# A change to a kernel

A Trainium2 kernel in Tile. Each change is traced through the code before it is run; then its result is given, and at the end why.

## The inputs

From the reference program:

~~~python
D_MODEL = 1024
BATCH = 1
SEQ = 1024
DEPTH = 1
DEC_BATCH = 8
DEC_SEQ = 1
PAST_LEN = 1024
PAGE_SIZE = 128
MLA_HEADS = 8
Q_LORA = 384
KV_LORA = 256
NOPE_DIM = 64
ROPE_DIM = 32
V_DIM = 64
ROPE_THETA = 10000.0
Q_BLOCK = 128
M_HEADS = 4
M_DIM = 128
CHUNK = 128
MLA_WIDTH = MLA_HEADS * V_DIM
MLSTM_WIDTH = M_HEADS * M_DIM
MIX_WIDTH = MLA_WIDTH + MLSTM_WIDTH
D_FF = 2816
PLE_DIM = 256
EPS = 1e-6
OFF_KV = Q_LORA
OFF_KR = OFF_KV + KV_LORA
OFF_MQ = OFF_KR + ROPE_DIM
OFF_MK = OFF_MQ + MLSTM_WIDTH
OFF_MV = OFF_MK + MLSTM_WIDTH
OFF_MO = OFF_MV + MLSTM_WIDTH
OFF_MI = OFF_MO + MLSTM_WIDTH
OFF_MF = OFF_MI + M_HEADS
IN_COLS = OFF_MF + M_HEADS
kernel_name = "hymba_mla_mlstm_macaron_step"
_first_inputs = setup_inputs
_narrow_inputs = setup_inputs
~~~

The reference program's inputs, by name, type and shape:

~~~text
x_prompt: float32 [1, 1024, 1024]
x_sample: float32 [8, 1, 1024]
p_prompt: float32 [1, 1, 1024, 256]
p_sample: float32 [1, 8, 1, 256]
cache_ckv: float32 [1, 80, 128, 256]
cache_krope: float32 [1, 80, 128, 32]
state_C: float32 [1, 8, 4, 128, 128]
state_n: float32 [1, 8, 4, 128]
state_m: float32 [1, 8, 4]
page_table: int32 [8, 8]
g_ff1: float32 [1, 1024]
w_ff1_gate: float32 [1, 1024, 2816]
w_ff1_up: float32 [1, 1024, 2816]
w_ff1_down: float32 [1, 2816, 1024]
g_mix: float32 [1, 1024]
w_in: float32 [1, 1024, 2728]
g_q: float32 [1, 384]
w_uq: float32 [1, 384, 768]
g_kv: float32 [1, 256]
w_uk: float32 [1, 256, 512]
w_uv: float32 [1, 256, 512]
b_gate_i: float32 [1, 4]
b_gate_f: float32 [1, 4]
g_attn_out: float32 [1, 512]
g_mlstm_out: float32 [1, 4, 128]
w_out: float32 [1, 1024, 1024]
g_ff2: float32 [1, 1024]
w_ff2_gate: float32 [1, 1024, 2816]
w_ff2_up: float32 [1, 1024, 2816]
w_ff2_down: float32 [1, 2816, 1024]
g_ple: float32 [1, 1024]
w_ple_gate: float32 [1, 1024, 1024]
w_ple_proj: float32 [1, 256, 1024]
g_final: float32 [1024]
~~~

## The kernel

This version passes the check below. Parts that the changes do not touch are left out, as marked.

~~~python
import heapq
from contextlib import ExitStack
import concourse.bass as bass
from concourse import mybir
from concourse._compat import with_exitstack
F32 = mybir.dt.float32
F32R = mybir.dt.float32r
I32 = mybir.dt.int32
AF = mybir.ActivationFunctionType
ALU = mybir.AluOpType
AX = mybir.AxisListType
PSUM = bass.MemoryType.PSUM
D = 1024
S = 1024
NB_S = 8
T = S + NB_S
G = 3
N = T // G
GS = [slice(g * N, (g + 1) * N) for g in range(G)]
# ... lines 20 to 26 stand in the diff
NC = S // CH
N_PAGES = 8
PAGE = 128
KV = 256
QL = 384
EPS = 1e-6
NEG = -1.0e30
RSQ = AF.Abs_reciprocal_sqrt
POOL_ADDS = 5
POOL_LO = 5
NBIG = 43
# ... lines 38 to 45 stand in the diff
LOOK = 3
LAT_FIN = 12.0
EARLY = 3
LIFT_POOL = (0, 2, 4)
WARM = 14
ACT_NORM = (1, 3, 5)
SKEW = 3
# ... lines 53 to 56 left out
MID2 = (0, 1)
# ... lines 58 to 64 left out
LAT_W = 12.0
# ... lines 66 to 72 left out
ML_GAP = 1
ML_E = 3.5
ML_E3 = 3.6
MIX_X = (2, 2)
MIX_M0 = (1, 4)
MIX_N0 = (0, 0)
# ... lines 79 to 85 stand in the diff
G_FF1, G_MIX, G_FF2, G_PLE, G_FIN, G_Q, G_KV, G_AT, G_ML = 0, 8, 16, 24, 32, 40, 43, 45, 49
class Emitter:
    def __init__(self):
        self.t = 0.0
        self.q = []
        self.n = 0
        self.gens = []
    def later(self, us, fn):
        heapq.heappush(self.q, (self.t + us, self.n, fn))
        self.n += 1
    def add(self, gen, every, delay=0.0):
        self.gens.append([gen, every, self.t + delay])
    def spend(self, us):
        self.t += us
        while self.q and self.q[0][0] <= self.t:
            heapq.heappop(self.q)[2]()
        for g in list(self.gens):
            while g[2] <= self.t:
                g[2] += g[1]
                if next(g[0], self) is self:
                    self.gens.remove(g)
                    break
    def finish(self, gen):
        for g in list(self.gens):
            if g[0] is gen:
                self.gens.remove(g)
        for _ in gen:
            pass
    def flush(self):
        while self.q:
            heapq.heappop(self.q)[2]()
@with_exitstack
def trunk(ctx: ExitStack, tc, I, O):
    nc = tc.nc
    pe, act, dve, pool, sp = nc.tensor, nc.scalar, nc.vector, nc.gpsimd, nc.sync
    em = Emitter()
# ... lines 122 to 132 left out
    def B(shape, dt=F32, p="b"):
        t = big.tile(shape, dt, tag="b", name=nm(p))
        return t
    def SC(n=N, dt=F32, rows=128, p="s"):
        t = scr.tile([rows, n], dt, tag="s", name=nm(p))
        return t
# ... lines 139 to 144 left out
    def PS(shape, p="ps"):
        t = psp.tile(shape, F32, tag="ps", name=nm(p))
        return t
# ... lines 148 to 152 left out
    def split(hi, lo, src, eng=None):
        act.copy(hi, src)
        if eng is pool:
            pool.tensor_tensor(out=lo, in0=src, in1=hi.bitcast(F32), op=ALU.subtract)
        else:
            dve.tensor_tensor(out=lo, in0=src, in1=hi.bitcast(F32), op=ALU.subtract)
    def loadw(ap, n, parts=1):
        raw = B([128, n * 128], F32, "wr")
        hi = B([128, n, 128], F32R, "wh")
        lo = B([128, n, 128], F32R, "wl")
        r3 = raw.rearrange("p (k f) -> p k f", k=n)
        m = n // parts
        for j in range(parts):
            sp.dma_start(out=raw[:, j * m * 128:(j + 1) * m * 128], in_=ap[:, j * m * 128:(j + 1) * m * 128])
            split(hi[:, j * m:(j + 1) * m, :], lo[:, j * m:(j + 1) * m, :], r3[:, j * m:(j + 1) * m, :])
        return hi, lo
    def mm3(ps, whi, wlo, xhi, xlo, first, last):
        pe.matmul(ps, whi, xhi, start=first, stop=False)
        pe.matmul(ps, whi, xlo, start=False, stop=False)
        pe.matmul(ps, wlo, xhi, start=False, stop=last)
    def mmk(ps, w, x, c):
        wh, wl = w
        n = len(x)
        for k in range(n):
            mm3(ps, wh[:, k, :], wl[:, k, :], x[k][0][:, c], x[k][1][:, c], k == 0, k == n - 1)
    class Acts:
        def __init__(self, p):
            self.p = p
            self.g = [None] * G
            self.last = None
        def alloc(self, g):
            if self.last is None:
                self.last = B([128, G, N], F32R, self.p)
            self.g[g] = [B([128, 3, N], F32R, self.p) for _ in range(5)]
        def at(self, k, lo, g):
            i = 2 * k + lo
            if i == 15:
                return self.last[:, g, :]
            return self.g[g][i // 3][:, i % 3, :]
        def outs(self, g, k0=0, n=KD):
            return [(self.at(k, 0, g), self.at(k, 1, g)) for k in range(k0, k0 + n)]
    def mmg(ps, w, x, g):
        wh, wl = w
        for k in range(KD):
            mm3(ps, wh[:, k, :], wl[:, k, :], x.at(k, 0, g), x.at(k, 1, g), k == 0, k == KD - 1)
    def newton(r, v, t):
        dve.scalar_tensor_tensor(out=t, in0=r, scalar=-0.5, in1=r, op0=ALU.mult, op1=ALU.mult)
        dve.tensor_tensor(out=t, in0=t, in1=v, op=ALU.mult)
        dve.scalar_tensor_tensor(out=r, in0=t, scalar=1.5, in1=r, op0=ALU.add, op1=ALU.mult)
    def rsqrt(v, n):
        r, t = TN([128, n], p="r"), TN([128, n], p="t")
# ... lines 204 to 216 stand in the diff
                pool.tensor_tensor(out=acc[0], in0=acc[0], in1=q, op=ALU.add)
            else:
                dve.tensor_tensor(out=acc[1], in0=acc[1], in1=q, op=ALU.add)
        if acc[1] is not None:
            dve.tensor_tensor(out=acc[0], in0=acc[0], in1=acc[1], op=ALU.add)
        return acc[0]
    def norm_r(acc, d, n, r=None):
        ps = PS([128, 512], "ns")[:, 0:n]
        pe.matmul(ps, ones, acc, start=True, stop=True)
        if r is None:
            r = SC(n, p="r")
        v, t = SC(n, p="v"), SC(n, p="t")
        act.activation(r, ps, RSQ, bias=epsc, scale=1.0 / d)
        dve.tensor_scalar(out=v, in0=ps, scalar1=1.0 / d, scalar2=EPS, op0=ALU.mult, op1=ALU.add)
        newton(r, v, t)
        return r
    def norm_b(acc, srcs, outs, g0, c, full=None):
        r = norm_r(acc, 128 * len(srcs), c.stop - c.start)
        for k, s in enumerate(srcs):
            if full is None:
                x = SC(N, p="xf")
            else:
                x = full[k][:, c]
            dve.scalar_tensor_tensor(out=x, in0=s[:, c], scalar=gc[:, g0 + k:g0 + k + 1], in1=r, op0=ALU.mult, op1=ALU.mult)
            if outs is not None:
                split(outs[k][0], outs[k][1], x, pool if k < POOL_LO else None)
    class Norm:
        def __init__(self, h, p, g0):
# ... lines 245 to 258 stand in the diff
            self.x.alloc(g)
            norm_b(self.acc.pop(g), self.h, self.x.outs(g), self.g0, GS[g])
    def pair(p):
        return (B([128, T], F32R, p + "h"), B([128, T], F32R, p + "l"))
    def units(n, early):
        out = []
        for g in range(G):
            out += [(i, g) for i in range(early)]
# ... lines 267 to 412 stand in the diff
    b32 = C([32, 2], name="b32")
    b4 = C([MH, 2], name="b4")
    def consts():
        for t, n in ((ident, "ident"), (mask_qk, "mask_qk"), (mask_st, "mask_st"), (dmask, "dmask"), (b32, "b32"), (b4, "b4")):
            sp.dma_start(out=t, in_=I[n])
# ... lines 418 to 429 stand in the diff
    def spill_h():
        for k in range(KD):
            sp.dma_start(out=hsp[k * 128:(k + 1) * 128, :], in_=h[k])
    zs = {}
    sq = C([128, 4, MH, NB_S], name="sq")
    heads = {}
    def head_evac(hd, i):
        def f(ps, c):
            if hd not in heads:
                heads[hd] = {}
            if i not in heads[hd]:
                heads[hd][i] = B([128, S], F32, "qkvo"[i] + "m")
            dst = heads[hd][i]
            n = min(c.stop, S) - c.start
            parts = [(dst[:, c.start:c.start + n], ps[:, 0:n])]
            if c.stop > S:
                parts.append((sq[:, i, hd, :], ps[:, n:n + NB_S]))
            for d, s in parts:
                if i == 1:
                    act.activation(d, s, AF.Copy, scale=KSCALE)
                elif i == 3:
                    act.activation(d, s, AF.Sigmoid)
                else:
                    dve.tensor_copy(d, s)
        return f
    def win_unit(i, g):
        for j in range(i, min(i + AHEAD_IN, 22)):
            if j not in win_w:
                load_in(j)
        ps = PS([128, N], "pz")
        mmg(ps, win_w[i], u, g)
        c = GS[g]
# ... lines 462 to 493 left out
    def gates():
# ... lines 495 to 497 left out
        for i in range(2):
            rows = slice(64 + 32 * i, 64 + 32 * i + MH)
# ... lines 500 to 549 left out
        gs = TN([MH, 2, NB_S], p="gs")
# ... lines 551 to 571 left out
        sp.dma_start(out=trig, in_=I["trig"])
# ... lines 573 to 583 left out
    def mlstm(hd):
        q, k, v, o = (heads[hd][i] for i in range(4))
        nmb = B([128, NC, CH], F32, "nmb")
        sp.dma_start(out=nmb, in_=md2[hd].partition_broadcast(128))
# ... lines 588 to 602 left out
        st = {}
# ... lines 604 to 647 left out
        for _ in range(1 + ML_GAP):
# ... lines 649 to 660 left out
        def store():
            sp.dma_start(out=O["C_p"][hd], in_=caug[:, 0:CH])
            sp.dma_start(out=O["n_p"][:, hd:hd + 1], in_=caug[:, CH:CH + 1])
            sp.dma_start(out=xd[hd], in_=x)
# ... lines 665 to 686 left out
        sp.dma_start(out=ct, in_=I["state_C"][:, :, hd, :].rearrange("b d e -> d b e"))
# ... lines 688 to 694 left out
        sp.dma_start(out=vsd[hd], in_=vs)
        vb = B([128, NB_S, 128], F32, "vb")
        sp.dma_start(out=vb, in_=vsd[hd].partition_broadcast(128))
# ... lines 698 to 712 left out
        sp.dma_start(out=O["C_s"][:, hd].rearrange("b d e -> d b e"), in_=ct)
        yield
    def mlstm_sample_out():
        sp.dma_start(out=O["n_s"], in_=nst)
# ... lines 717 to 719 left out
        pd = PS([128, n], "pd1")
        pe.matmul(pd, ones, qn, start=True, stop=True)
# ... lines 722 to 731 left out
        pe.matmul(pd2, ones, qn, start=True, stop=True)
# ... lines 733 to 735 left out
    us = units(22, EARLY)
# ... lines 737 to 770 left out
    sp.dma_start(out=cos4, in_=I["trig4"][0])
    sp.dma_start(out=sin4, in_=I["trig4"][1])
# ... lines 773 to 781 left out
    def load_q(i):
        raw = B([128, 2, 3 * 128], F32, "uq")
        sp.dma_start(out=raw, in_=I["w_uq"][2 * i:2 * i + 2].rearrange("m p f -> p m f"))
        hi, lo = (B([128, 2, 3, 128], F32R, "uqh") for _ in range(2))
# ... lines 786 to 788 left out
        def f():
            sp.dma_start(out=dst[rows, :], in_=qp[:, 0:S])
        em.later(6.0, f)
    def q_rope(r, w):
        qp = B([128, T], F32, "qr")
        for g in range(G):
            c = GS[g]
            p1, p2 = PS([128, N]), PS([128, N])
            mmk(p1, w[0], cq, c)
            mmk(p2, w[1], cq, c)
            qf, t2 = qp[:, c], SC(p="t2")
# ... lines 800 to 809 left out
        sp.dma_start(out=ukT, in_=I["w_ukT"][:, 2 * p:2 * p + 2, :])
# ... lines 811 to 832 left out
    def load_uk():
        wr = B([128, 4, 2 * 128], F32, "uk")
        sp.dma_start(out=wr, in_=I["w_uk"].rearrange("m p f -> p m f"))
        hi, lo = (B([128, 4, 2, 128], F32R, "ukh") for _ in range(2))
        split(hi, lo, wr.rearrange("p m (k f) -> p m k f", k=2))
        return hi, lo
    def load_uv():
        uvr = B([128, 2, 512], F32, "uvr")
        sp.dma_start(out=uvr, in_=I["w_uv"])
        hi, lo = (B([128, 2, 512], F32R, "uvh") for _ in range(2))
        split(hi, lo, uvr)
        return hi, lo
    def k_pair(p, w):
        for hf in range(2):
# ... lines 847 to 849 left out
            if hf == 0:
                kk = B([128, S], F32, "kk")
# ... lines 852 to 870 left out
        sp.dma_start(out=qp[0:64, :], in_=qnd[64 * hd:64 * hd + 64, :])
        sp.dma_start(out=kp[0:64, :], in_=kd[64 * hd:64 * hd + 64, :])
        sp.dma_start(out=qp[64:96, :], in_=qrd[32 * hd:32 * hd + 32, :])
# ... lines 874 to 913 left out
    def sample_attention():
        nk = C([96, 3, NB_S], name="nk")
        sp.dma_start(out=nk[:, 0, :], in_=cks[0:96, 0, :])
        sp.dma_start(out=nk[0:32, 1, :], in_=cks[96:128, 0, :])
        sp.dma_start(out=nk[32:96, 1, :], in_=cks[0:64, 1, :])
        sp.dma_start(out=nk[0:64, 2, :], in_=cks[64:128, 1, :])
# ... lines 920 to 926 left out
        sp.dma_start(out=uvr, in_=I["w_uv"])
# ... lines 928 to 944 left out
        nxt = load_t(0, 0)
        yield
        for bt in range(2):
            P = B([128, S], F32, "sP")
            for pp in range(4):
                kts = nxt
                nxt = load_t(bt, pp + 1) if pp < 3 else None
# ... lines 952 to 984 left out
            for i in range(2):
                ps = PS([128, 4, 128], "sT")
                for j in range(4):
                    pg = 4 * i + j
# ... lines 989 to 993 left out
            for pg in range(8):
# ... lines 995 to 997 left out
                elif pg == 6 and bt == 0:
                    nxt = load_t(1, 0)
# ... lines 1000 to 1063 left out
    def att_pv(hd, P, Q):
# ... lines 1065 to 1068 left out
        def tr(kb):
            j0 = max(0, kb - 4 * Q)
            ps = PS([128, 4, 128], "pT")
# ... lines 1072 to 1076 left out
            live = (slice(0, 4), slice(1, 4), slice(1, 4, 2), slice(1, 2))[j0]
            if kb % 2 == 0:
                dve.tensor_copy(px[:, live, :], ps[:, live, :])
            else:
                act.copy(px[:, live, :], ps[:, live, :])
            pxs[kb] = px
        for kb in range(SKEW):
            tr(kb)
            yield
        for kb in range(nkb):
            if kb + SKEW < nkb:
                tr(kb + SKEW)
            yield
            j0 = max(0, kb - 4 * Q)
            px = pxs.pop(kb)
            v = vtok[kb][:, 64 * hd:64 * hd + 64]
            for i, p0 in enumerate(PV_LIVE[j0]):
                if p0 < 2:
                    pe.matmul(po[64 * i:64 * i + 64, p0 * 128:256], v, px[:, 2 * i + p0:2 * i + 2, :].rearrange("p j q -> p (j q)"),
                              start=kb == 0, stop=kb == nkb - 1 - i)
            px = None
        r0 = 64 * (hd % 2)
        t = aT[hd // 2][r0:r0 + 64, 512 * Q:512 * Q + 512].rearrange("p (j q) -> p j q", j=4)
        act.copy(t[:, 0:4:3, :], po[0:64].rearrange("p (j q) -> p j q", j=2))
# ... lines 1101 to 1133 stand in the diff
        for hd in range(MH):
            x = B([128, NC, CH], F32, "xr")
            sp.dma_start(out=x, in_=xd[hd])
            xm.append(x)
    def mix_m(g):
        c0, c1 = g * N // CH, min((g + 1) * N - 1, S - 1) // CH + 1
        o = g * N - c0 * CH
        n = min((g + 1) * N, S) - g * N
        for hd in range(MH):
            gcol = gc[:, G_ML + hd:G_ML + hd + 1]
            ps = PS([128, 512], "hT")
            for c in range(c0, c1):
                pe.transpose(ps[:, (c - c0) * CH:(c - c0 + 1) * CH], xm[hd][:, c, :], ident)
            parts = [(ps[:, o:o + n], 0, n)]
            if g == G - 1:
                parts.append((xs[:, hd * NB_S:(hd + 1) * NB_S], n, N))
            for src, a, b in parts:
                hh, hl = mixin.at(4 + hd, 0, g)[:, a:b], mixin.at(4 + hd, 1, g)[:, a:b]
# ... lines 1152 to 1158 stand in the diff
        wo[m] = loadw(I["w_out"][m], KD)
        h.append(B([128, T], F32, "h2"))
        sp.dma_start(out=h[m], in_=hsp[m * 128:(m + 1) * 128, :])
    def out_unit(m, g):
        for j in range(m, min(m + AHEAD, KD)):
            if j not in wo:
                load_o(j)
        if g == 0:
            wh, wl = wo[m]
            pm, pa = PS([128, N], "wom"), PS([128, N], "woa")
            for ps, k0 in ((pm, 4), (pa, 0)):
                for k in range(k0, k0 + 4):
                    mm3(ps, wh[:, k, :], wl[:, k, :], mixin.at(k, 0, g), mixin.at(k, 1, g), k == k0, k == k0 + 3)
            t = SC(p="wt")
            dve.tensor_tensor(out=t, in0=pa, in1=accs[0], op=ALU.mult)
            dve.tensor_tensor(out=h[m][:, GS[g]], in0=pm, in1=h[m][:, GS[g]], op=ALU.add)
            (pool if m in WO_POOL else dve).tensor_tensor(out=h[m][:, GS[g]], in0=h[m][:, GS[g]], in1=t, op=ALU.add)
        else:
            ps = PS([128, N], "wo")
            mmg(ps, wo[m], mixin, g)
            dve.tensor_tensor(out=h[m][:, GS[g]], in0=ps, in1=h[m][:, GS[g]], op=ALU.add)
        if g == G - 1:
            wo[m] = None
        em.spend(3.5)
    items = [(hd, Q) for hd in range(HEADS) for Q in range(2)]
    Ps = {}
    def scores():
        for n, (hd, Q) in enumerate(items):
# ... lines 1187 to 1205 left out
    for _ in vs:
# ... lines 1207 to 1210 left out
    def at(left, i):
        if (left, i) == MIX_X:
            mix_x()
        if (left, i) == MIX_M0:
            mixin.alloc(0)
            mix_m(0)
        if (left, i) == MIX_N0:
            load_o(0)
            load_o(1)
            for k, (hi, lo) in enumerate(mixin.outs(0, 0, 4)):
                x = SC(p="xf")
                dve.tensor_scalar(out=x, in0=aT[k][:, GS[0]], scalar1=gc[:, G_AT + k:G_AT + k + 1], scalar2=None, op0=ALU.mult)
                split(hi, lo, x, pool if k < 2 else None)
            accs.append(norm_a(aT, GS[0]))
        if (left, i) == MIX_B0:
            accs[0] = norm_r(accs[0], 512, N)
        if (left, i) == MIX_M1:
            mixin.alloc(1)
            mix_m(1)
        if (left, i) in OUT_AT:
            out_unit(OUT_AT.index((left, i)), 0)
    accs = []
    for n, (hd, Q) in enumerate(items):
        pv = att_pv(hd, Ps.pop(n), Q)
        steps = SKEW + 1 + 4 * Q + 4
        left = len(items) - 1 - n
        for i, _ in enumerate(pv):
            em.spend(0.6)
            at(left, i)
            while done < 4 * (n + 1) + LEAD + 4 * (i + 1) / steps:
                next(sc)
                done += 1
    for g in em.gens:
        for _ in g[0]:
            pass
    em.gens = []
    em.flush()
    qps = kT = vtok = None
    mixin.alloc(2)
    for m in range(len(OUT_AT), KD):
        out_unit(m, 0)
        for g in (1, 2):
            if m == MIX_A[g - 1]:
                accs.append(norm_a(aT, GS[g]))
            if m == MIX_B[g - 1]:
                norm_b(accs[g], aT, mixin.outs(g, 0, 4), G_AT, GS[g])
        if m == MIX_M2:
# ... lines 1258 to 1287 stand in the diff
        for j in range(m, min(m + LOOK, KD)):
            if j not in wp:
                load_p(j)
        i = g * KD + m
        for j in range(len(pjs), min(i + PJ, G * KD)):
            pj = SC(p="pj")
            act.dma_start(out=pj, in_=ppd[j % KD * 128:(j % KD + 1) * 128, GS[j // KD]])
            pjs.append(pj)
        pj = pjs[i]
        pjs[i] = None
        pg = PS([128, N], "pl")
        mmg(pg, wp[m], xp, g)
        s = SC(p="sg")
        act.activation(s, pg, AF.Sigmoid)
        if i == G * KD - 1:
            act.activation(warm, epsc, RSQ)
        dve.tensor_tensor(out=s, in0=s, in1=pj, op=ALU.mult)
        dve.tensor_tensor(out=h[m][:, c], in0=h[m][:, c], in1=s, op=ALU.add)
        q = SC(p="sq")
# ... lines 1307 to 1309 left out
        elif m < KD - 1:
            pool.tensor_tensor(out=fin[g], in0=fin[g], in1=q, op=ALU.add)
        else:
            last[g] = q
        if m in POOL_FIN:
            act.mul(h[m][:, c], h[m][:, c], gc[:, G_FIN + m:G_FIN + m + 1])
        em.spend(3.5)
    fin, last, pjs = {}, {}, []
    def final(g):
        c = GS[g]
        ps = PS([128, 512], "ns")[:, 0:N]
        pe.matmul(ps, ones, fin[g], start=True, stop=False)
        pe.matmul(ps, ones, last[g], start=False, stop=True)
        r, v, t = SC(p="r"), SC(p="v"), SC(p="t")
        act.activation(r, ps, RSQ, bias=epsc, scale=1.0 / D)
        dve.tensor_scalar(out=v, in0=ps, scalar1=1.0 / D, scalar2=EPS, op0=ALU.mult, op1=ALU.add)
        newton(r, v, t)
        for m in FIN_ORDER:
            if m in POOL_FIN:
                pool.tensor_tensor(out=h[m][:, c], in0=h[m][:, c], in1=r, op=ALU.mult)
            else:
                dve.scalar_tensor_tensor(out=h[m][:, c], in0=h[m][:, c], scalar=gc[:, G_FIN + m:G_FIN + m + 1], in1=r, op0=ALU.mult, op1=ALU.mult)
        def out():
            for m in FIN_ORDER:
                sp.dma_start(out=O["y"][m * 128:(m + 1) * 128, c], in_=h[m][:, c])
        em.later(8.0, out)
    for g in range(G):
        for m in range(KD):
            ple_unit(m, g)
        em.later(LAT_FIN if g < G - 1 else 0.0, lambda g=g: final(g))
    em.flush()
def _layout(x):
    import numpy as np
    f = {k: np.asarray(v) for k, v in x.items()}
    def tiles(w):
        k, n = w.shape
        return np.ascontiguousarray(w.reshape(k // 128, 128, n // 128, 128).transpose(2, 1, 0, 3).reshape(n // 128, 128, k))
    a = {}
    a["xT"] = np.ascontiguousarray(np.concatenate([f["x_prompt"][0], f["x_sample"][:, 0]], 0).T)
    a["peT"] = np.ascontiguousarray(np.concatenate([f["p_prompt"][0, 0], f["p_sample"][0, :, 0]], 0).T)
# ... lines 1350 to 1356 stand in the diff
    gi = [mi + j % 4 for j in range(32)]
    gf = [mi + 4 + j % 4 for j in range(32)]
    cols = [kr + j for j in range(32)] + [kr + (j + 16) % 32 for j in range(32)] + gi + gf
    cols += [QL + j for j in range(KV)] + [j for j in range(QL)]
    for hd in range(4):
        for i in range(4):
            cols += [mq + i * 512 + hd * 128 + j for j in range(128)]
    a["w_in"] = tiles(f["w_in"][0][:, cols])
# ... lines 1365 to 1370 left out
    a["w_uq"] = tiles(f["w_uq"][0][:, cols])
    a["w_uk"] = tiles(f["w_uk"][0])
    a["w_uv"] = np.ascontiguousarray(f["w_uv"][0].reshape(2, 128, 512).transpose(1, 0, 2))
    a["w_ukT"] = np.ascontiguousarray(f["w_uk"][0].reshape(256, 8, 64).transpose(2, 1, 0))
    a["w_out"] = tiles(f["w_out"][0])
    a["w_pg"] = tiles(f["w_ple_gate"][0])
    a["w_pp"] = tiles(f["w_ple_proj"][0])
    g = [f[n].reshape(-1, 128) for n in ("g_ff1", "g_mix", "g_ff2", "g_ple", "g_final", "g_q", "g_kv", "g_attn_out", "g_mlstm_out")]
    a["gcols"] = np.ascontiguousarray(np.concatenate(g, 0).T)
    ck, cr = f["cache_ckv"][0], f["cache_krope"][0]
    a["cN"] = np.ascontiguousarray(ck.reshape(-1, KV))
    ct = np.concatenate([ck, cr], -1).transpose(0, 2, 1)
    n = ct.shape[0]
    a["cT"] = np.ascontiguousarray(ct.reshape(n, 3, 96, 128).transpose(0, 2, 1, 3).reshape(n * 96, 384))
    a["state_C"] = np.ascontiguousarray(f["state_C"][0].transpose(0, 2, 1, 3))
    a["state_n"] = np.ascontiguousarray(f["state_n"][0].transpose(2, 1, 0))
    a["state_m"] = np.ascontiguousarray(f["state_m"][0].T)
    a["page_table"] = np.ascontiguousarray(f["page_table"].reshape(-1))
    bi, bf = f["b_gate_i"][0], f["b_gate_f"][0]
# ... lines 1390 to 1425 left out
def kernel(**inputs):
# ... lines 1427 to 1431 left out
    I = {k[3:]: nc.dram_tensor(k, v.shape, mybir.dt.from_np(v.dtype), kind="ExternalInput").ap() for k, v in arrays.items()}
# ... lines 1433 to 1437 left out
~~~

## The check

Each version is built for the chip and then run in the instruction-level simulator with its race detector on. The run must end, and the outputs must be finite and agree with the reference within bounds. A version can fail by a data race, a semaphore race, a deadlock, NaN or inf, wrong values, a read of memory that it has not written, or a refusal by the build. The simulator fills memory that was never written with NaN and refuses most reads of bytes that still belong to an earlier tile. Tile gives a tile its slot at its first write; tiles of one tag take their slots in the order in which the code first writes them, while other ready work may be reordered; a deadlock over slots is found when the kernel is built. The race detector takes semaphore waits and drains, with what follows from them, as order. Queue order serves between TensorE's matmuls and transposes, except in the row-tile case below; on another engine it does not order a compute instruction's write after an earlier compute instruction's read, whatever the distance. It also counts as data races, when nothing orders them, two engines on one PSUM bank and 32-partition quadrant, reads included; two matmuls from different row tiles of one tiling mode into one bank and quadrant; and two Pool instructions in which different Q7 cores both read or both write the same 16 partitions, the cores being counted from each operand's start partition. A wait on an engine's compute instruction covers its earlier compute instructions. Most reads of SBUF or PSUM bytes last written under another tensor's name are refused, padding included.

## Change 1, to the kernel above

~~~diff
--- before.py
+++ after.py
@@ -20,7 +20,12 @@
 KD = D // 128
 D_FF = 2816
 NF = D_FF // 128
-FBLOCKS = [5, 5, 5, 5, 2]
+QN = T // 4
+QS = [slice(q * QN, (q + 1) * QN) for q in range(4)]
+HC = 2 * QN
+NPAIR = NF // 2
+NCH = 2 * NPAIR
+AHEAD_D = 5
 HEADS = 8
 MH = 4
 CH = 128
@@ -38,8 +43,10 @@
 LAT_B = 5.0
 LAT_IN = (5.0, 4.0, 12.0)
 LAT_P = (5.0, 5.0, 20.0)
-AH_IN = {(1, 0): (0,), (1, 1): (1,), (2, 1): (2,)}
-AH_P = {(1, 0): (0,), (1, 1): (1,), (2, 0): (2,), (2, 1): (3,)}
+AH_IN = {(3, 12): (0,), (4, 4): (1,), (4, 12): (2,)}
+PL_A, PL_B = 13, 5
+BUILD_AT = (2, 4, 5, 6)
+AH_P = {(3, 12): (0,), (4, 4): (1,), (4, 10): (2,), (4, 16): (3,)}
 POOL_FIN = (1, 3, 5)
 FIN_ORDER = (0, 1, 2, 4, 3, 6, 5, 7)
 PJ = 2
@@ -79,7 +86,6 @@
 MIX_B0 = (0, 7)
 MIX_M1 = (0, 3)
 SA_E, SA_D = 4.5, 14.0
-PP_E, PP_D = 3.5, 33.0
 TSIM = True
 SCALE = 96.0 ** -0.5
 KSCALE = 128.0 ** -0.5
@@ -204,13 +210,13 @@
         act.activation(r, v, RSQ)
         newton(r, v, t)
         return r
-    def norm_a(srcs, c):
+    def norm_a(srcs, c, adds=POOL_ADDS):
         n = c.stop - c.start
         acc = [None, None]
         for i, s in enumerate(srcs):
             q = SC(n, p="sq")
             act.activation(q, s[:, c], AF.Square)
-            j = 0 if i < POOL_ADDS else 1
+            j = 0 if i < adds else 1
             if acc[j] is None:
                 acc[j] = q
             elif j == 0:
@@ -245,14 +251,6 @@
             self.h, self.g0 = h, g0
             self.x = Acts(p)
             self.acc = {}
-            self.r = {}
-        def lift(self, g, k):
-            x = SC(p="xf")
-            dve.tensor_scalar(out=x, in0=self.h[k][:, GS[g]], scalar1=gc[:, self.g0 + k:self.g0 + k + 1], scalar2=None, op0=ALU.mult)
-            hi, lo = self.x.outs(g, k, 1)[0]
-            split(hi, lo, x, pool if k in LIFT_POOL else None)
-        def scale(self, g, r):
-            self.r[g] = norm_r(self.acc.pop(g), D, N, r)
         def a(self, g):
             self.acc[g] = norm_a(self.h, GS[g])
         def b(self, g):
@@ -267,146 +265,341 @@
         for i in range(early, n):
             out += [(i, g) for g in range(G)]
         return out
-    def ffn(h, nrm, wg, wu, wd, nxt, order, begin, mid, ahead, lat, aheads, late={}):
-        xn = nrm.x
-        w = {}
-        hid = {}
-        outs = []
-        f0 = 0
-        def load(f, parts=1):
-            w[f] = [loadw(x[f], KD, parts) for x in (wg, wu)]
-            hid[f] = pair("hd")
-        def unit(f, g):
-            if f not in w:
-                load(f)
-            c = GS[g]
-            hp = hid[f]
-            pg = PS([128, N], "pg")
-            pu = PS([128, N], "pu")
-            mmg(pg, w[f][0], xn, g)
-            if (f, g) in mid:
-                mid[f, g](load)
-            mmg(pu, w[f][1], xn, g)
-            em.spend(7.0)
-            def out():
-                s = SC(p="si")
-                if g in nrm.r:
-                    dve.tensor_tensor(out=s, in0=pg, in1=nrm.r[g], op=ALU.mult)
-                    act.activation(s, s, AF.Silu)
-                    pool.tensor_tensor(out=s, in0=s, in1=nrm.r[g], op=ALU.mult)
+    def operands(at, rr, g0, hf, x):
+        raw = {}
+        def put(n, src):
+            hi, lo = B([128, 4, QN], F32R, "xh"), B([128, 4, QN], F32R, "xl")
+            split(hi, lo, src)
+            x[n] = (hi, lo)
+        for n, kh, j in (("b11", 0, 0), ("b21", 1, 0), ("b12", 0, 1), ("b22", 1, 1)):
+            q = 2 * hf + j
+            t = raw[n] = B([128, 4, QN], F32, "xf")
+            for k in range(4):
+                kk = 4 * kh + k
+                dve.scalar_tensor_tensor(out=t[:, k, :], in0=at(kk, q), scalar=gc[:, g0 + kk:g0 + kk + 1], in1=rr[:, QS[q]], op0=ALU.mult, op1=ALU.mult)
+            put(n, t)
+            yield
+        t = None
+        for n, a, b in (("t1", "b12", "b11"), ("t3", "b22", "b12"), ("t2", "b22", "b11"), ("t4", "b21", "b22")):
+            o = "b22" if n == "t2" else "b21" if n == "t4" else b
+            dve.tensor_tensor(out=raw[o], in0=raw[a], in1=raw[b], op=ALU.subtract)
+            put(n, raw[o])
+            if n == "t3":
+                raw.pop("b12")
+            if n == "t2":
+                raw.pop("b11")
+            yield
+        raw.clear()
+    def weights(ap, j, plain):
+        r1, r2 = (B([128, 2, 512], F32, "wr") for _ in range(2))
+        sp.dma_start(out=r1.rearrange("p a f -> p (a f)"), in_=ap[2 * j])
+        sp.dma_start(out=r2.rearrange("p a f -> p (a f)"), in_=ap[2 * j + 1])
+        rr = [r1, r2]
+        del r1, r2
+        def work():
+            r1, r2 = rr
+            rr.clear()
+            a11, a12, a21, a22 = r1[:, 0], r1[:, 1], r2[:, 0], r2[:, 1]
+            o = {}
+            def put(names, src):
+                hi, lo = B([128, 2, 512], F32R, "wh"), B([128, 2, 512], F32R, "wl")
+                split(hi, lo, src)
+                for i, n in enumerate(names):
+                    o[n] = (hi[:, i], lo[:, i])
+            yield o
+            if plain:
+                put(("p0", "p1"), r1)
+                yield
+                put(("p2", "p3"), r2)
+                return
+            put(("b11", "b21"), r1)
+            s1 = B([128, 512], F32, "ws")
+            dve.tensor_tensor(out=s1, in0=a21, in1=a22, op=ALU.add)
+            dve.tensor_tensor(out=a21, in0=a11, in1=a21, op=ALU.subtract)
+            dve.tensor_tensor(out=a11, in0=s1, in1=a11, op=ALU.subtract)
+            dve.tensor_tensor(out=a12, in0=a12, in1=a11, op=ALU.subtract)
+            yield
+            put(("t2", "b22"), r1)
+            r1 = a11 = a12 = None
+            yield
+            hl = B([128, 2, 512], F32R, "wa")
+            split(hl[:, 0], hl[:, 1], s1)
+            o["t1"] = (hl[:, 0], hl[:, 1])
+            s1 = None
+            yield
+            put(("t3", "t4"), r2)
+        return work
+    def ffn(build, X, pre, part, resid, h, nxt, ahead, lat, aheads):
+        W = [I["wg" + part], I["wu" + part]]
+        wd = I["wd" + part]
+        hidd = tc.dram_tile([NF, 128, T], F32, name="hid" + part)
+        wraw, ops, gens = pre
+        def want(i):
+            if i < NCH and i not in wraw and i not in gens:
+                wraw[i] = weights(W[i % 2], i // 2, i < 2)
+        def ready(i, steps=9):
+            if i >= NCH:
+                return
+            if i not in gens:
+                want(i)
+                gens[i] = wraw.pop(i)()
+                ops[i] = next(gens[i])
+            for _ in range(steps):
+                if next(gens[i], gens) is gens:
+                    break
+        def mm(ps, w, x, first, last):
+            (whi, wlo), (xhi, xlo) = w, x
+            for k in range(4):
+                c = slice(k * 128, (k + 1) * 128)
+                pe.matmul(ps, whi[:, c], xhi[:, k, :], start=first and k == 0, stop=False, skip_group_check=True)
+                pe.matmul(ps, whi[:, c], xlo[:, k, :], start=False, stop=False, skip_group_check=True)
+                pe.matmul(ps, wlo[:, c], xhi[:, k, :], start=False, stop=last and k == 3, skip_group_check=True)
+            em.spend(1.43)
+        gs = [None, None]
+        def store(i, hf, o):
+            pool.dma_start(out=hidd[i - 1:i + 1, :, hf * HC:(hf + 1) * HC].rearrange("a p c -> p a c"),
+                           in_=o.rearrange("p (a q) n -> p a (q n)", a=2))
+        def plain(i, hf):
+            o = B([128, 4, QN], F32, "hp" if i % 2 else "gs")
+            for q in range(2):
+                for a in range(2):
+                    ps = PS([128, QN], "cp")
+                    for kh in range(2):
+                        mm(ps, ops[i]["p%d" % (2 * a + kh)], X[hf][("b1", "b2")[kh] + "12"[q]], kh == 0, kh == 1)
+                    d = o[:, 2 * a + q]
+                    if i % 2 == 0:
+                        act.activation(d, ps, AF.Silu)
+                    else:
+                        dve.tensor_tensor(out=d, in0=ps, in1=gs[hf][:, 2 * a + q], op=ALU.mult)
+                yield
+            if i % 2 == 0:
+                gs[hf] = o
+            else:
+                gs[hf] = None
+                X[hf].pop("b12")
+                store(i, hf, o)
+            if hf == 1:
+                ops.pop(i)
+        def chain(i):
+            up = i % 2
+            last = i == NCH - 1
+            b1, b2, b3, o, c1, u2, u3 = ([None, None] for _ in range(7))
+            def product(ps, n, first, lst):
+                for hf in range(2):
+                    mm(ps[hf], ops[i][n], X[hf][n], first, lst)
+                    yield hf
+                ops[i].pop(n)
+                if last:
+                    for hf in range(2):
+                        X[hf].pop(n)
+            for hf in range(2):
+                b1[hf] = PS([128, QN], "c1")
+            for hf in product(b1, "b11", True, True):
+                o[hf] = B([128, 4, QN], F32, "hp" if up else "gs")
+                c1[hf] = SC(QN, p="c1")
+                act.copy(c1[hf], b1[hf])
+            for hf in range(2):
+                b2[hf] = PS([128, QN], "c2")
+            for hf in product(b2, "b21", True, True):
+                dve.tensor_tensor(out=o[hf][:, 0], in0=b2[hf], in1=c1[hf], op=ALU.add)
+                if not up:
+                    act.activation(o[hf][:, 0], o[hf][:, 0], AF.Silu)
+                b2[hf] = c1[hf] = None
+            ready(i + 1, 1)
+            for hf in product(b1, "t2", False, True):
+                u2[hf] = SC(QN, p="u2")
+                act.copy(u2[hf], b1[hf])
+            for hf in range(2):
+                b3[hf] = PS([128, QN], "c3")
+            for hf in product(b3, "t1", True, True):
+                pass
+            for hf in product(b1, "t3", False, True):
+                u3[hf] = SC(QN, p="u3")
+                act.copy(u3[hf], b1[hf])
+                dve.tensor_tensor(out=o[hf][:, 3], in0=b3[hf], in1=u3[hf], op=ALU.add)
+                if not up:
+                    act.activation(o[hf][:, 3], o[hf][:, 3], AF.Silu)
+                u3[hf] = None
+            ready(i + 1, 1)
+            for hf in product(b1, "t4", False, True):
+                if up:
+                    dve.tensor_tensor(out=o[hf][:, 2], in0=b1[hf], in1=gs[hf][:, 2], op=ALU.mult)
                 else:
-                    act.activation(s, pg, AF.Silu)
-                p = SC(p="hp")
-                dve.tensor_tensor(out=p, in0=s, in1=pu, op=ALU.mult)
-                split(hp[0][:, c], hp[1][:, c], p)
-            outs.append(out)
-            while len(outs) > late.get((f, g), 0):
-                outs.pop(0)()
-            if g == G - 1:
-                w[f] = None
-        def down(m, g, dw, fs):
-            c = GS[g]
-            pd = PS([128, N], "pd")
-            mmk(pd, dw, [hid[f] for f in fs], c)
-            dve.scalar_tensor_tensor(out=h[m][:, c], in0=pd, scalar=0.5, in1=h[m][:, c], op0=ALU.mult, op1=ALU.add)
-            em.spend(0.44 * len(fs))
-        begin(w, hid)
-        for bi, fb in enumerate(FBLOCKS):
-            fs = list(range(f0, f0 + fb))
-            if bi == 0:
-                us = order + [(f, g) for f in fs[max(i for i, _ in order) + 1:] for g in range(G)]
-            else:
-                us = [(f, g) for f in fs for g in range(G)]
-            if bi < len(FBLOCKS) - 1:
-                for f, g in us:
-                    unit(f, g)
-                for m in range(KD):
-                    dw = loadw(wd[m][:, f0 * 128:(f0 + fb) * 128], fb)
-                    for g in range(G):
-                        down(m, g, dw, fs)
-            else:
-                for f in fs:
-                    load(f)
-                dws = []
-                for m4 in range(0, KD, 4):
-                    raw = B([128, 4, fb * 128], F32, "wr")
-                    sp.dma_start(out=raw, in_=wd[m4:m4 + 4, :, f0 * 128:(f0 + fb) * 128].rearrange("m p f -> p m f"))
-                    wh, wl = (B([128, 4, fb, 128], F32R, p) for p in ("wh", "wl"))
-                    split(wh, wl, raw.rearrange("p m (k f) -> p m k f", k=fb))
-                    for m in range(4):
-                        dws.append((wh[:, m], wl[:, m]))
-                wh = wl = raw = None
-                def close(g, ms):
-                    for m in ms:
-                        down(m, g, dws[m], fs)
-                    if ms[-1] == KD - 1:
-                        nxt.a(g)
-                        em.later(lat[g], lambda: nxt.b(g))
-                def halves(g):
-                    unit(fs[0], g)
-                    if g:
-                        close(g - 1, range(4))
-                    for i in aheads.get((g, 0), ()):
-                        ahead(i)
-                    unit(fs[1], g)
-                    xn.g[g] = None
-                    for i in aheads.get((g, 1), ()):
-                        ahead(i)
-                    if g:
-                        close(g - 1, range(4, KD))
-                for g in range(G):
-                    halves(g)
-                xn.last = None
-                close(G - 1, range(KD))
-            for f in fs:
-                hid[f] = None
-            f0 += fb
+                    act.activation(o[hf][:, 2], b1[hf], AF.Silu)
+                b1[hf] = None
+            ready(i + 1, 1)
+            for hf in product(b3, "b22", False, True):
+                dve.tensor_tensor(out=o[hf][:, 1], in0=b3[hf], in1=u2[hf], op=ALU.add)
+                b3[hf] = u2[hf] = None
+                if not up:
+                    act.activation(o[hf][:, 1], o[hf][:, 1], AF.Silu)
+                    gs[hf] = o[hf]
+                else:
+                    for a, b in ((0, 2), (3, 4)):
+                        dve.tensor_tensor(out=o[hf][:, a:b], in0=o[hf][:, a:b], in1=gs[hf][:, a:b], op=ALU.mult)
+                    gs[hf] = None
+                    store(i, hf, o[hf])
+                o[hf] = None
+            ops.pop(i)
+            ready(i + 1)
+            want(i + 2)
+        ready(0)
+        ready(1)
+        steps = {(0, 0): (4, 4), (1, 0): (6, 8), (0, 1): (10, 12), (1, 1): (14, 16)}
+        build(2)
+        for hf in range(2):
+            for i in range(2):
+                for _, n in zip(plain(i, hf), steps[i, hf]):
+                    build(n)
+            if hf == 0:
+                want(2)
+        ready(2)
+        want(3)
+        for i in range(2, NCH):
+            chain(i)
+        passes = [(0, (0, 1)), (0, (2,)), (1, (0,)), (1, (1,)), (1, (2,))]
+        seq = [(p, f) for p in range(len(passes)) for f in range(NF)]
+        wdh, hid = {}, {}
+        def load_wd(mh, p):
+            raw = B([128, 2, 512], F32, "wr")
+            sp.dma_start(out=raw, in_=wd[2 * p:2 * p + 2, :, mh * 512:(mh + 1) * 512].rearrange("f p c -> p f c"))
+            hi, lo = (B([128, 2, 512], F32R, x) for x in ("wh", "wl"))
+            split(hi, lo, raw)
+            wdh[mh, p] = (hi, lo)
+        def load_hid(p, g, t):
+            n = min(3, NF - 3 * t)
+            raw = B([128, 3, N], F32, "hr")
+            sp.dma_start(out=raw[:, 0:n], in_=hidd[3 * t:3 * t + n, :, GS[g]].rearrange("f p c -> p f c"))
+            hi, lo = (B([128, 3, N], F32R, x) for x in ("hh", "hl"))
+            split(hi[:, 0:n], lo[:, 0:n], raw[:, 0:n])
+            hid[p, g, t] = (hi, lo)
+        def load_h(m):
+            h.append(B([128, T], F32, "h"))
+            sp.dma_start(out=h[m], in_=resid(m))
+        loads = []
+        for n, (p, f) in enumerate(seq):
+            mh, gset = passes[p]
+            if f % 2 == 0 and (p == 0 or passes[p - 1][0] != mh):
+                loads.append((n, lambda mh=mh, f=f: load_wd(mh, f // 2)))
+            if f % 3 == 0:
+                for g in gset:
+                    loads.append((n, lambda p=p, g=g, f=f: load_hid(p, g, f // 3)))
+            if p in (0, 2) and f % 2 == 1 and 10 < f < 18:
+                loads.append((n + AHEAD_D, lambda m=4 * (p // 2) + (f - 11) // 2: load_h(m)))
+        for n, (p, f) in enumerate(seq):
+            mh, gset = passes[p]
+            while loads and loads[0][0] <= n + AHEAD_D:
+                loads.pop(0)[1]()
+            if f == 0:
+                acc = {(m, g): PS([128, N], "pd") for m in range(4) for g in gset}
+            whi, wlo = wdh[mh, f // 2]
+            for m in range(4):
+                c = slice(m * 128, (m + 1) * 128)
+                for g in gset:
+                    hi, lo = hid[p, g, f // 3]
+                    mm3(acc[m, g], whi[:, f % 2, c], wlo[:, f % 2, c], hi[:, f % 3, :], lo[:, f % 3, :], f == 0, f == NF - 1)
+                    if f == NF - 1:
+                        t = h[4 * mh + m][:, GS[g]]
+                        dve.scalar_tensor_tensor(out=t, in0=acc.pop((m, g)), scalar=0.5, in1=t, op0=ALU.mult, op1=ALU.add)
+            whi = wlo = hi = lo = None
+            if f % 2 == 1 and gset[-1] == G - 1:
+                wdh.pop((mh, f // 2))
+            if f % 3 == 2 or f == NF - 1:
+                for g in gset:
+                    hid.pop((p, g, f // 3))
+            em.spend(1.9 * len(gset))
+            for i in aheads.get((p, f), ()):
+                ahead(i)
+            if f == NF - 1 and mh == 1:
+                g = gset[0]
+                nxt.a(g)
+                em.later(lat[g], lambda g=g: nxt.b(g))
     ones = C([128, 128], name="ones")
     dve.memset(ones, 1.0)
     epsc = C([128, 1], name="epsc")
     dve.memset(epsc, EPS)
-    h = [B([128, T], F32, "h") for _ in range(KD)]
-    def load_x(g, k0=0, n=KD):
-        for k in range(k0, k0 + n):
-            sp.dma_start(out=h[k][:, GS[g]], in_=I["xT"][k * 128:(k + 1) * 128, GS[g]])
-    n1 = Norm(h, "xn", G_FF1)
+    h = []
     warm = C([128, 1], name="warm")
     gc = C([128, 53], name="gc")
     mask_qk = C([128, 512], name="mask_qk")
     qzr = C([128, 3 * NB_S * 32], name="qz")
-    def begin(w, hid):
-        act.activation(warm, epsc, RSQ)
-        pw = PS([128, 128], "pw")
-        for i in range(WARM):
-            pe.matmul(pw, ones, ones, start=i == 0, stop=i == WARM - 1)
+    ppd = tc.dram_tile([D, T], F32, name="ppd")
+    def ple_proj():
+        raws, pep = [], []
+        for j in range(2):
+            t = B([128, T], F32, "pe")
+            sp.dma_start(out=t, in_=I["peT"][j * 128:(j + 1) * 128, :])
+            raw = B([128, 4, 256], F32, "wr")
+            sp.dma_start(out=raw, in_=I["w_pp"][4 * j:4 * j + 4].rearrange("m p f -> p m f"))
+            raws.append(raw)
+            pep.append((pair("pe"), t))
         sp.dma_start(out=gc, in_=I["gcols"])
-        load_x(0, 0, 2)
-        for k in range(2):
-            n1.lift(0, k)
-        w0 = [loadw(I["wg1"][0], KD, 2)]
-        load_x(0, 2, KD - 2)
-        for k in range(2, KD):
-            n1.lift(0, k)
-        w0.append(loadw(I["wu1"][0], KD))
-        w[0] = w0
-        hid[0] = pair("hd")
-        load_x(1)
-        for k in range(KD):
-            n1.lift(1, k)
-        n1.a(0)
-        load_x(2)
-        for k in range(KD):
-            n1.lift(2, k)
-    def more(load):
-        n1.a(1)
-        load(1)
-        n1.a(2)
-    n1.x.alloc(0)
-    n1.x.alloc(1)
-    n1.x.alloc(2)
-    rs = [mask_qk[:, 0:N], qzr[:, 0:N], qzr[:, N:2 * N]]
-    mid1 = {(0, 0): more, (0, 2): lambda _: (n1.scale(0, rs[0]), n1.scale(1, rs[1])), (1, 0): lambda _: n1.scale(2, rs[2])}
-    late1 = {(0, 0): 1, (0, 1): 2, (0, 2): 2}
+        for pp, t in pep:
+            split(pp[0], pp[1], t)
+        pep = [x[0] for x in pep]
+        t = None
+        wjs = []
+        for m4 in range(2):
+            wj = [B([128, 4, 2, 128], F32R, "wj") for _ in range(2)]
+            split(wj[0], wj[1], raws[m4].rearrange("p m (k f) -> p m k f", k=2))
+            wjs.append(wj)
+        raws.clear()
+        raw = None
+        yield
+        for m in range(KD):
+            wj = wjs[m // 4]
+            t = B([128, T], F32, "pj")
+            for g in range(G):
+                ps = PS([128, N], "pj")
+                mmk(ps, (wj[0][:, m % 4], wj[1][:, m % 4]), pep, GS[g])
+                act.copy(t[:, GS[g]], ps)
+                if g == G - 1:
+                    pool.dma_start(out=ppd[m * 128:(m + 1) * 128, :], in_=t)
+                yield
+    act.activation(warm, epsc, RSQ)
+    pw = PS([128, 128], "pw")
+    for i in range(WARM):
+        pe.matmul(pw, ones, ones, start=i == 0, stop=i == WARM - 1)
+    pl = ple_proj()
+    next(pl)
+    rows = [None, None]
+    def load_rows(hf):
+        rows[hf] = [B([128, 2, HC], F32, "xr") for _ in range(4)]
+        for i in range(4):
+            sp.dma_start(out=rows[hf][i], in_=I["xT"][256 * i:256 * i + 256, hf * HC:(hf + 1) * HC].rearrange("(k p) c -> p k c", k=2))
+    def row(k, q):
+        return rows[q // 2][k // 2][:, k % 2, (q % 2) * QN:(q % 2 + 1) * QN]
+    r1 = B([128, T], F32, "rr")
+    def stat1(q):
+        acc = norm_a([row(k, q) for k in range(KD)], slice(0, QN), 3)
+        return lambda: norm_r(acc, D, QN, r1[:, QS[q]])
+    load_rows(0)
+    pre1 = ({0: weights(I["wg1"], 0, True), 1: weights(I["wu1"], 0, True)}, {}, {})
+    load_rows(1)
+    X1 = [{}, {}]
+    st = [stat1(q) for q in range(2)]
+    for _ in range(PL_A):
+        next(pl, None)
+    for f in st:
+        f()
+    g1 = [operands(row, r1, G_FF1, hf, X1[hf]) for hf in range(2)]
+    next(g1[0])
+    next(g1[0])
+    for _ in range(PL_B):
+        next(pl, None)
+    st = [stat1(q) for q in range(2, 4)]
+    for _ in pl:
+        pass
+    for f in st:
+        f()
+    st = f = None
+    done1 = [2]
+    def build1(n):
+        while done1[0] < n:
+            next(g1[done1[0] // 4 % 2])
+            done1[0] += 1
+            if done1[0] == 8:
+                rows[0] = rows[1] = None
     ident = C([128, 128], name="ident")
     mask_st = C([128, 128], name="mask_st")
     dmask = C([128, 2, 8], name="dmask")
@@ -418,12 +611,10 @@
         for j in range(2):
             sp.dma_start(out=qzr[:, j * 384:(j + 1) * 384], in_=I["mask_qk"][:, 0:384])
     nu = Norm(h, "u", G_MIX)
-    first = [(0, 0), (1, 0), (0, 1), (1, 1), (0, 2), (1, 2)]
     win_w = {}
     def load_in(i):
         win_w[i] = loadw(I["w_in"][i], KD)
-    ffn(h, n1, I["wg1"], I["wu1"], I["wd1"], nu, [(0, 0), (0, 1), (0, 2)], begin, mid1, load_in, LAT_IN, AH_IN, late1)
-    n1 = None
+    ffn(build1, X1, pre1, "1", lambda m: I["xT"][m * 128:(m + 1) * 128, :], h, nu, load_in, LAT_IN, AH_IN)
     u = nu.x
     em.later(CONST_LAT, consts)
     hsp = tc.dram_tile([D, T], F32, name="hsp")
@@ -1101,33 +1292,8 @@
         act.copy(t[:, 1:3, :], po[64:128].rearrange("p (j q) -> p j q", j=2))
         pts.clear()
         yield
-    ppd = tc.dram_tile([D, T], F32, name="ppd")
-    def ple_proj():
-        pep = []
-        for k in range(2):
-            t = B([128, T], F32, "pe")
-            sp.dma_start(out=t, in_=I["peT"][k * 128:(k + 1) * 128, :])
-            pp = pair("pe")
-            split(pp[0], pp[1], t)
-            pep.append(pp)
-        for m4 in range(4):
-            raw = B([128, 2, 256], F32, "wr")
-            sp.dma_start(out=raw, in_=I["w_pp"][2 * m4:2 * m4 + 2].rearrange("m p f -> p m f"))
-            wj = B([128, 2, 4, 128], F32R, "wj")
-            split(wj[:, 0], wj[:, 1], raw.rearrange("p m (k f) -> p (m k) f", k=2))
-            yield
-            for i in range(2):
-                m = 2 * m4 + i
-                for g in range(G):
-                    ps = PS([128, N], "pj")
-                    mmk(ps, (wj[:, 0, 2 * i:2 * i + 2], wj[:, 1, 2 * i:2 * i + 2]), pep, GS[g])
-                    t = SC(p="pj")
-                    act.copy(t, ps)
-                    em.later(6.0, lambda m=m, g=g, t=t: sp.dma_start(out=ppd[m * 128:(m + 1) * 128, GS[g]], in_=t))
-                    yield
     em.add(mlstm_sample_out(), 5.0)
     em.add(sample_attention(), SA_E, SA_D)
-    em.add(ple_proj(), PP_E, PP_D)
     mixin = Acts("mx")
     xm = []
     def mix_x():
@@ -1152,7 +1318,6 @@
                 act.activation(hh, src, AF.Copy, scale=gcol)
                 dve.scalar_tensor_tensor(out=hl, in0=src, scalar=gcol, in1=hh.bitcast(F32), op0=ALU.mult, op1=ALU.subtract)
         em.spend(1.4)
-    n2 = Norm(None, "xn", G_FF2)
     wo = {}
     h = []
     def load_o(m):
@@ -1258,30 +1423,42 @@
             mix_m(2)
             xm.clear()
     aT = None
-    n2.h = h
     mixin.g[0] = None
-    n2.a(0)
-    em.later(LAT_W, lambda: n2.b(0))
+    X2 = [{}, {}]
+    r2 = B([128, T], F32, "rr")
+    hsp2 = tc.dram_tile([D, T], F32, name="hsp2")
+    stat = {0: norm_a(h, GS[0])}
+    h2 = list(h)
+    g2 = [operands(lambda k, q: h2[k][:, QS[q]], r2, G_FF2, hf, X2[hf]) for hf in range(2)]
+    done2 = [0]
+    def build2(n):
+        while done2[0] < n:
+            next(g2[done2[0] // 4 % 2])
+            done2[0] += 1
+            if done2[0] == 8:
+                h2.clear()
+    em.later(LAT_W, lambda: norm_r(stat.pop(0), D, N, r2[:, GS[0]]))
     for m in range(KD):
         out_unit(m, 1)
     mixin.g[1] = None
-    n2.a(1)
-    em.later(LAT_B, lambda: n2.b(1))
+    stat[1] = norm_a(h, GS[1])
+    em.later(LAT_B, lambda: norm_r(stat.pop(1), D, N, r2[:, GS[1]]))
     for m in range(KD):
         out_unit(m, 2)
+        if m in BUILD_AT:
+            build2(1 + BUILD_AT.index(m))
     mixin = None
-    n2.a(2)
-    def begin2(w, hid):
-        for f in range(2):
-            w[f] = [loadw(I[x][f], KD) for x in ("wg2", "wu2")]
-            hid[f] = pair("hd")
-    mid2 = {MID2: lambda _: n2.b(2)}
+    stat[2] = norm_a(h, GS[2])
+    for k in range(KD):
+        pool.dma_start(out=hsp2[k * 128:(k + 1) * 128, :], in_=h[k])
+    h = []
+    pre2 = ({i: weights(I[x], 0, True) for i, x in enumerate(("wg2", "wu2"))}, {}, {})
+    em.later(LAT_B, lambda: norm_r(stat.pop(2), D, N, r2[:, GS[2]]))
     npl = Norm(h, "xp", G_PLE)
     wp = {}
     def load_p(j):
         wp[j] = loadw(I["w_pg"][j], KD)
-    ffn(h, n2, I["wg2"], I["wu2"], I["wd2"], npl, first, begin2, mid2, load_p, LAT_P, AH_P)
-    n2 = None
+    ffn(build2, X2, pre2, "2", lambda m: hsp2[m * 128:(m + 1) * 128, :], h, npl, load_p, LAT_P, AH_P)
     xp = npl.x
     def ple_unit(m, g):
         c = GS[g]
@@ -1350,7 +1527,7 @@
     for i in "12":
         a["wg" + i] = tiles(f[f"w_ff{i}_gate"][0])
         a["wu" + i] = tiles(f[f"w_ff{i}_up"][0])
-        a["wd" + i] = tiles(f[f"w_ff{i}_down"][0])
+        a["wd" + i] = np.ascontiguousarray(f[f"w_ff{i}_down"][0].reshape(NF, 128, D))
     kr = QL + KV
     mq = kr + 32
     mi = mq + 2048
~~~

### Trace

1. The diff, hunk by hunk.
   - Constants: T = 1032, so QN = 258 and HC = 516. NPAIR = 11, NCH = 22, AHEAD_D = 5. AH_IN and AH_P are re-keyed by (pass, f).
   - `norm_a` takes `adds`. `lift`, `scale` and `self.r` leave `Norm`.
   - `ffn` is replaced: `operands` and `weights` build a seven-product scheme on tag "b"; `plain` and `chain` use PSUM tag "ps"; `hidd` is a DRAM tile; five down passes follow.
   - The start is rewritten: `pw` at trunk level, `ple_proj` first, `rows`, `r1`, `build1`.
   - The old `ple_proj` and its `em.add` go. The second FFN gets `r2`, `hsp2`, `h2`, `build2`.
   - `_layout`: `wd` becomes [22, 128, 1024].

2. Does the algebra hold? `ap[2 * j]` is output tile 2j, and its two 512-column halves are A11 and A12; `ap[2 * j + 1]` gives A21 and A22. In `work`, s1 = A21+A22, a21 becomes A11-A21, a11 becomes s1-A11, and a12 becomes A12-(s1-A11). In `operands`, t1 = b12-b11 lands in "b11", t3 = b22-b12 in "b12", t2 = b22-t1 in "b22", and t4 = b21-t2 in "b21". With b1 = P1, `o[:, 0]` = A11·B11 + A12·B21. After "t2", b1 = U2. After "t3", b1 = U3, and `o[:, 3]` = U3 + S1·t1. "t4" adds A22·(b21-t2), the sign that C21 needs. "b22" adds S4·B22 to b3, and u2 completes C12. The four blocks are right, at indices 2a+q as `store` expects.

3. PSUM accumulation in b1: `start=first and k == 0` is true only in "b11". "t2", "t3" and "t4" run without start after reads of the partial sum. The Trainium skill says that a matmul without first_mm adds where the bit is set and that a synchronised read in mid-group is allowed. Each accumulator has its own bank, since PSUM tiles are padded to one. Tile orders the `act.copy` before the next matmul. Six banks are live in `chain`. `skip_group_check` is a builder argument whose handling is not printed.

4. Trips of `plain`. For (0,0), q=0 uses b11 and b21. In FFN 1 both were built by two `next(g1[0])`. `build(4)` then makes b12 and b22 before q=1. (1,0) drives 6 and 8, which are `g[1]`'s four raw operands, before (0,1) begins. (0,1) and (1,1) drive 12 and 16, the eight differences, before `chain(2)`. `zip` advances `plain` first, so the tail after its last yield runs. "b12" is popped at i=1 and no chain uses it.

5. r2 before its readers: quarter 1 is columns 258 to 515, spanning GS[0] and GS[1]. The GS[1] norm fires 5.0 after the g=1 units, by the second unit of g=2; build 3 comes at m=5. Quarter 2 spans into GS[2], whose norm is due 5.0 later; the first half of `plain(0, 0)` spends 4·1.43 = 5.72, and `build(6)` comes afterwards. All writes are traced before the reads.

6. Down passes: `loads` holds entries (n+5) among entries (n). The entry for n=11 is 16 and holds back (12, load_wd) until loop trip 11; it is used at trip 12. At trip 17, 22 pops and 18 follows. Last trip: t=7 loads one tile (`min(3, 22 - 21)`) and f=21 reads index 0. h tiles 0 to 3 load in pass 0 at f=11 to 17, and 4 to 7 in pass 2. `nxt.a(0)` comes after pass 2, when all eight exist. `hidd` and `hsp2` are Tile DRAM tiles, so load after store is ordered.

7. Eight accumulators in pass 0: `acc` is 4 × 2 = 8 tiles, all the banks there are. Can anything else hold one? `pw` is now bound at trunk level and never set to None. Its accessors are the 14 warm-up matmuls only. The release is described as depending on all accessors of the tile; on that reading the bank frees long before. If a Python reference counted, the eighth accumulator would find seven slots and the build would find a deadlock. Lines 122 to 132, with the pool's `bufs`, are left out. This stays open in part. No callback allocates PSUM inside pass 0: the norm of GS[2] has fired by step 5.

8. "b" slots at the tightest places, with NBIG = 43 and slots of 4128 bytes, which no new tile exceeds. Pass 3 at f=12: h 8, `wdh` 11 pairs = 22, `nu.x` 6, hid t=4 and t=5 = 4, total 40. `load_in(0)` adds raw, hi and lo: 43, which fits exactly. This count includes neither r1 nor the two raw tiles per half in the suspended `g1` generators, whose `raw.clear()` is never reached. Their last accesses are long past, so release by accessors frees them. Counted as held they would be five more, and `load_in` would stick.

9. Pass 4: `nxt.b(1)` needs 5 tiles at f=2 while about 40 are live, so its last writes wait. Matmuls of f=3 to 8 need only hid t=1 and t=2, loaded before. They release `wdh` pairs and hid tiles: after f=8, h 8 + wdh 14 + x 11 + weights 2 + `load_in(1)` 3 = 38, and t=3 brings 41. Progress holds. In the building phase, X 30, weights 4, raws 2 and outputs 2, with r1 and raws, stay within 43.

10. Legality: 258 columns fit a bank; Pool touches SBUF only through DMA; the hi copies go through `act.copy`. `wd[2 * p:2 * p + 2, :, ...]` matches the new layout. `gc` is loaded in the first `next(pl)`, before `operands`. `ppd` is written by Pool DMAs of whole rows, far before `ple_unit`. The removed names `first`, `PP_E`, `n1` and `n2` have no printed user left.

11. Weighing: arithmetic, order and indices close. The riskiest new access is the eighth accumulator of pass 0, closed by the release of `pw` after its last matmul. The exact fit of 43 slots in step 8 points the same way. The one competing outcome is a slot deadlock at build, through references kept in `pw`, `r1` and `g1`. The forecast is a pass, with that reserve.

Verdict before the run: it passes the check (chance of passing: 66 in 100).

### Result

The version passed the check.

## Why change 1 passed

A near version read memory that it had not written, or went out of bounds:

~~~text
RuntimeError: Attempt to read data for sbuf tensor rr_2396_14679 (id: 1706) accessed memory that's potentially conflicting with
  - mx_2268_14098 (line 139, id: 1618)
~~~

From that version to this one:

~~~diff
--- before.py
+++ after.py
@@ -46,4 +46,5 @@
 AH_IN = {(3, 12): (0,), (4, 4): (1,), (4, 12): (2,)}
 PL_A, PL_B = 13, 5
+BUILD_AT = (2, 4, 5, 6)
 AH_P = {(3, 12): (0,), (4, 4): (1,), (4, 10): (2,), (4, 16): (3,)}
 POOL_FIN = (1, 3, 5)
@@ -445,5 +446,5 @@
         ready(0)
         ready(1)
-        steps = {(0, 0): [2, 0], (1, 0): [2, 2], (0, 1): [2, 2], (1, 1): [2, 2]}
+        steps = {(0, 0): (4, 4), (1, 0): (6, 8), (0, 1): (10, 12), (1, 1): (14, 16)}
         build(2)
         for hf in range(2):
@@ -453,5 +454,4 @@
             if hf == 0:
                 want(2)
-        build(99)
         ready(2)
         want(3)
@@ -596,12 +596,9 @@
     done1 = [2]
     def build1(n):
-        for _ in range(n):
-            i = done1[0]
-            order = (0, 0, 0, 0, 1, 1, 1, 1, 0, 0, 0, 0, 1, 1, 1, 1)
-            if i < len(order):
-                next(g1[order[i]])
-                if i == 7:
-                    rows[0] = rows[1] = None
-                done1[0] += 1
+        while done1[0] < n:
+            next(g1[done1[0] // 4 % 2])
+            done1[0] += 1
+            if done1[0] == 8:
+                rows[0] = rows[1] = None
     ident = C([128, 128], name="ident")
     mask_st = C([128, 128], name="mask_st")
@@ -1436,12 +1433,9 @@
     done2 = [0]
     def build2(n):
-        for _ in range(n):
-            i = done2[0]
-            order = (0, 0, 0, 0, 1, 1, 1, 1, 0, 0, 0, 0, 1, 1, 1, 1)
-            if i < len(order):
-                next(g2[order[i]])
-                if i == 7:
-                    h2.clear()
-                done2[0] += 1
+        while done2[0] < n:
+            next(g2[done2[0] // 4 % 2])
+            done2[0] += 1
+            if done2[0] == 8:
+                h2.clear()
     em.later(LAT_W, lambda: norm_r(stat.pop(0), D, N, r2[:, GS[0]]))
     for m in range(KD):
@@ -1452,6 +1446,6 @@
     for m in range(KD):
         out_unit(m, 2)
-        if m in (2, 4, 5, 6):
-            build2(1)
+        if m in BUILD_AT:
+            build2(1 + BUILD_AT.index(m))
     mixin = None
     stat[2] = norm_a(h, GS[2])
~~~

The likeliest place to break was `r2` in the second FFN. Its columns for `GS[2]` (688 to 1031) are written only by `em.later(LAT_B, lambda: norm_r(stat.pop(2), D, N, r2[:, GS[2]]))`, 5.0 units of `em` time later. Quarter 2 (516 to 773) needs 86 of them.

The `out_unit` loop builds four items through `build2(1 + BUILD_AT.index(m))`. Then `ffn` calls `build(2)` with no `em.spend` in between. `while done2[0] < n:` makes that call do nothing, since 4 is already reached. The first half of `plain(0, 0)` spends 4·1.43 = 5.72, so the norm is traced. `build(4)` adds nothing, and only `build(6)` reads quarter 2.

In the near version the argument was an increment. `build2(1)` ran four times, and `build(2)` then ran items 4 and 5, the only two that read quarter 2, reading columns 688 to 773 before their writer was traced. Its message names a tile `rr` against an `mx` tile. Likely this is `r2` in a slot that a `mixin` tile had held. FFN 1 was safe, since `r1` is complete before `build1` runs.

The rule, from the check's text and the message, is that most reads of SBUF or PSUM bytes last written under another tensor's name are refused. That the read is traced before its write comes from the code.

On a chip. No chip run of this version is shown, and a pass in the simulator leaves that open.

The trace in hindsight. Step 5 decided it: it names the late norm, 5.72 against 5.0, and `build(6)` after it. It does not say that FFN 2's `build(2)` must do nothing, and step 11 ranks the eighth PSUM accumulator above this read.

Step 3, "Six banks are live": six tiles are made, but `b2` has its last use before `b3` is first written, so in code order four are live. Step 10, "Pool touches SBUF only through DMA": `stat1` calls `norm_a` with 3, which issues two `pool.tensor_tensor` adds per quarter.

The pass settles for the build that `pw`, `r1` and the unfinished `g1` generators cause no slot deadlock, and that `skip_group_check` is accepted. Step 7 rested partly on the left-out pool lines.

To carry over. When a generator of operands is driven from several places around a delayed writer, run its counter through every call and check whether each argument is a target or an increment, and that the `em.spend` before each read reaches the writer's delay.
